# A change to a kernel

A Trainium2 kernel in raw Bass. Each change is traced through the code before it is run; then its result is given, and at the end why.

## The inputs

From the reference program:

~~~python
D_MODEL = 1024
BATCH = 1
SEQ = 512
DEPTH = 1
PLE_DIM = 256
HEAD_DIM = 64
A_Q_HEADS = 8
A_KV_HEADS = 2
A_GROUP = A_Q_HEADS // A_KV_HEADS
A_WINDOW = 128
B_HEADS = 8
B_PATTERNS = ((128, 1), (512, 4), (2048, 16))
N_HEADS_TOTAL = A_Q_HEADS + B_HEADS
A_Q = A_Q_HEADS * HEAD_DIM
A_KV = A_KV_HEADS * HEAD_DIM
B_W = B_HEADS * HEAD_DIM
D_IN = A_Q + 2 * A_KV + 3 * B_W
D_MIX = A_Q + B_W
D_FF = 2816
NUM_BUCKETS = 32
MAX_DISTANCE = 2048
BLOCK = 128
EPS = 1e-6
NEG_INF = -1e30
DEPTH_2 = 2
CTX_LEN = 256
GRID_W = 64
FOURIER_WIDTH = D_MODEL // 4
N_FOURIER_HEADS = 4
FOURIER_HEAD_DIM = FOURIER_WIDTH // N_FOURIER_HEADS
V_HEAD_DIM = 64
QK_NOPE_DIM = 64
QK_ROPE_DIM = 32
QK_HEAD_DIM = QK_NOPE_DIM + QK_ROPE_DIM
N_MLA_HEADS = (D_MODEL - FOURIER_WIDTH) // V_HEAD_DIM
MLA_WIDTH = N_MLA_HEADS * V_HEAD_DIM
Q_LORA_RANK = 384
KV_LORA_RANK = 128
MIX_WIDTH = FOURIER_WIDTH + MLA_WIDTH
IN_PROJ_WIDTH = FOURIER_WIDTH + Q_LORA_RANK + KV_LORA_RANK + QK_ROPE_DIM
def setup_inputs(seed=0):
    out = dict(first_inputs(seed))
    for name, value in second_inputs(seed + 1).items():
        if name != "x":
            out[name + "_2"] = value
    return out
def setup_inputs(seed=0):
    import zlib
    import numpy as np
    out = dict(_drawn_inputs(seed))
    spreads = {}
    factors = {'sinks': 8.0,
     'ffn2_pre_g': 2.878,
     'ffn2_post_g': 4.119,
     'ple_pre_g': 5.462,
     'ctx_2': 7.904,
     'c_ctx_2': 2.847,
     'b_ada_2': 3.662,
     'g_mix_2': 8.0,
     'b_fourier_2': 8.0,
     'g_q_a_2': 8.0,
     'w_q_b_2': 3.04,
     'g_kv_a_2': 8.0,
     'g_ffn_2': 8.0,
     'b_dw_2': 8.0,
     'g_final_2': 2.829}
    for name, (base, spread) in spreads.items():
        noise = np.random.default_rng([zlib.crc32(name.encode()), seed]).standard_normal(out[name].shape)
        drawn = base * np.exp(spread * noise) if base else spread * noise
        out[name] = __import__('jax').numpy.asarray(drawn.astype(out[name].dtype))
    for name, factor in factors.items():
        out[name] = (out[name] * factor).astype(out[name].dtype)
    return out
~~~

## The kernel

This version passes the check below. Parts that the changes do not touch are left out, as marked.

~~~python
from contextlib import ExitStack
import math
import numpy as np
import concourse.bass as bass
from concourse import mybir
F32 = mybir.dt.float32
F32R = mybir.dt.float32r
ALU = mybir.AluOpType
ACT = mybir.ActivationFunctionType
AX_X = mybir.AxisListType.X
P = 128
D = 1024
KD = D // P
TL, TC = 512, 256
# ... lines 15 to 25 left out
MLA_H, NOPE, ROPE = 12, 64, 32
MLA_SCALE = (NOPE + ROPE) ** -0.5
NMOD = 48
# ... lines 29 to 65 left out
class Cols:
    def __init__(self):
        self.at, self.n = {}, 0
    def add(self, name, tiles):
        self.at[name] = self.n
        self.n += tiles
# ... lines 72 to 80 left out
class Role:
    def __init__(self, sem, primed=0):
        self.sem, self.n, self.primed = sem, primed, primed
# ... lines 84 to 87 left out
class Span:
    def __init__(self, sem, base):
        self.sem, self.base = sem, base
    def on(self, k):
        v = self.base + k + 1
        return self.sem, max(v, 0) if isinstance(v, int) else v
# ... lines 94 to 103 left out
def build(nc, d):
    ctx = ExitStack()
    with ctx:
# ... lines 107 to 109 left out
        def sb(name, shape, dt=F32, at=None):
            size = int(np.prod(shape[1:])) * 4
            if at is None:
                at = place["next"]
                place["next"] += (size + 31) // 32 * 32
                assert place["next"] <= top, name
            return nc.alloc_sbuf_tensor_at(name, shape, dt, offset=at)
        KB = 1024
# ... lines 118 to 120 left out
        mod = sb("mod", [P, 2, NMOD, 2])
        gains = sb("gains", [P, 2, 2, 2, KD])
# ... lines 123 to 130 left out
        cx = sb("cx", [P, KD, TC])
# ... lines 132 to 136 left out
        XN = place["next"]
        xnh = sb("xnh", [P, KD, TL], F32R)
        xnl = sb("xnl", [P, KD, TL], F32R)
        HM = place["next"]
        hmh = sb("hmh", [P, KF, TL], F32R)
        hml = sb("hml", [P, KF, TL], F32R)
        SH = place["next"]
# ... lines 144 to 152 left out
        rstd = sb("rstd", [P, TL], at=SH)
        tmp = sb("tmp", [P, 2, TL], at=SH + 2 * KB)
        nt = dict(sq=sb("nt_sq", [P, 4, TL], at=HM + 60 * KB), rstd=rstd, tmp=tmp)
        nt_r2 = dict(nt, rstd=r2)
        fsb = sb("fsb", [P, 4, TL], at=XN)
        pn_ffn = dict(sq=sb("pf_sq", [P, 4, TL], at=XN + 8 * KB), rstd=rstd, tmp=tmp)
        pn_hm = dict(sq=sb("ph_sq", [P, 4, TL], at=HM + 48 * KB), rstd=rstd, tmp=tmp)
        f_hm = sb("f_hm", [P, KD, TL], at=HM + 72 * KB)
# ... lines 161 to 169 left out
        kh = sb("kh", [P, 10, TL], F32R, at=HM + 32 * KB)
        kl = sb("kl", [P, 10, TL], F32R, at=HM + 52 * KB)
        vh = sb("vh", [P, 4, 6 * 192], F32R, at=HM + 72 * KB)
        vl = sb("vl", [P, 4, 6 * 192], F32R, at=HM + 90 * KB)
        vt1 = sb("vt1", [P, TL], at=AR)
        sp = [sb(f"sp{i}", [P, 1280], at=at) for i, at in enumerate((AR, HM + 108 * KB))]
# ... lines 176 to 181 stand in the diff
        q2 = sb("q2", [96, MLA_H, TL], at=HM)
        k2 = sb("k2", [96, MLA_H, TL + TC], at=HM + 24 * KB)
        v2 = sb("v2", [P, 6, MLA_H * HD], at=HM + 60 * KB)
        qst2 = sb("qst2", [96, 2, TL], at=HM + 78 * KB)
        p2 = sb("p2", [P, 2, TL + TC], at=HM + 82 * KB)
        pt2 = sb("pt2", [P, 2, TL + TC], at=SH)
# ... lines 188 to 201 left out
        ps = ctx.enter_context(nc.psum_tensor("ps", [P, 8, TL], F32))
# ... lines 203 to 211 left out
        s_block2 = sem("block2_loads")
# ... lines 213 to 234 left out
        def col(name, n=0):
            return cols[:, bass.ds(COLS.at[name] + n, 1)]
# ... lines 237 to 255 left out
        def ring_act(e, base, n, evac=lambda j, i: None):
            def step(j, i):
                e.wait_ge(*used.on(base + BODY * i + j))
                evac(j, i)
                split_hi(e, base + j + HL, i)
            units(e, n, BODY, step)
        def ring_dve(e, base, n, evac=lambda j, i: None):
# ... lines 263 to 278 left out
        def dense(e, out, w, acts, T, kb=KD, wait_k=None):
# ... lines 280 to 295 left out
        class Setup:
            LOADS = 6
            def __init__(self):
                self.const = r["const"].span(4)
                self.negs = r["negs"].span(1)
                self.silu = r["silu_c"].span(1)
                self.first = None
                self.mm, self.relx = r["tab_mm"].span(1), r["relx"].span(1)
                self.tsb = r["tab_sb"].span(1)
# ... lines 305 to 346 left out
            def pe(self, e):
                e.wait_ge(*self.const.on(3))
# ... lines 349 to 357 left out
            def dve(self, e):
                self.wait(e)
                for s in range(RAW):
                    for n in range(4 * s, 4 * s + 4):
                        self.first.dve_scaled(e, n)
                    split_lo(e, s)
            def dve_rest(self, e):
                for s in range(RAW, HL):
                    split_lo(e, s)
                e.tensor_scalar(negs[:], negs[:], -1.0, None, ALU.mult).then_inc(self.negs.sem, 1)
        class Norm:
            def __init__(self, srcs, ready, T, dim, t, gain=None, shift=None, outs=None, plain=None, bank=4, order=None):
# ... lines 370 to 381 left out
            def act_squares(self, e, first=0, last=None):
                for n in range(first, self.n if last is None else last):
                    self.ready(e, n)
                    if n >= 4:
                        e.wait_ge(*self.ss.on(n - 4))
                    e.activation(self.t["sq"][:, n % 4, 0:self.T], self.srcs[n], ACT.Square).then_inc(self.sq.sem, 1)
            def pe_stats(self, e, first=0, last=None):
                for n in range(first, self.n if last is None else last):
                    e.wait_ge(*self.sq.on(n))
                    e.matmul(ps[:, self.bank, 0:self.T], ones[:], self.t["sq"][:, n % 4, 0:self.T], start=n == 0,
                             stop=n == self.n - 1, skip_group_check=True).then_inc(self.ss.sem, 1)
            def act_std(self, e, half=False):
                e.wait_ge(*self.ss.on(self.n - 1))
                f = 4.0 if half else 1.0
                e.activation(self.t["rstd"][:, 0:self.T], ps[:, self.bank, 0:self.T], ACT.Sqrt,
                             scale=f / self.dim, bias=eps[:, int(half):int(half) + 1]).then_inc(self.std.sem, 1)
            def dve_rstd(self, e):
                e.wait_ge(*self.std.on(0))
                e.reciprocal(self.t["rstd"][:, 0:self.T], self.t["rstd"][:, 0:self.T]).then_inc(self.rs.sem, 1)
            def act_scaled(self, e, first=0, last=None):
                for at in range(first, self.n if last is None else last):
                    n = self.order[at]
                    self.ready(e, n)
                    e.activation(self.outs[0][:, n, :], self.srcs[n], ACT.Copy, scale=self.gain(n)).then_inc(self.hi.sem, 1)
                    if at >= 4:
                        e.wait_ge(*self.ss.on(at - 4))
                    e.activation(self.t["sq"][:, at % 4, :], self.srcs[n], ACT.Square).then_inc(self.sq.sem, 1)
            def dve_scaled(self, e, at):
                n = self.order[at]
                e.wait_ge(*self.hi.on(at))
# ... lines 412 to 438 stand in the diff
                    e.scalar_tensor_tensor(out=self.plain[:, n, 0:self.T], in0=self.srcs[n], scalar=self.gain(n),
                                           in1=self.t["rstd"][:, 0:self.T], op0=ALU.mult,
                                           op1=ALU.mult).then_inc(self.out.sem, 1)
        class Modulation:
            def __init__(self, l):
                self.l, self.first = l, take("ada", NMOD)
                self.prod, self.prod_d = r["prod"].span(NMOD), r["prod_d"].span(NMOD)
                self.acc = r["mod_acc"].span(2 * NMOD)
                self.mod, self.gain = r["mod"].span(1), r["gain"].span(4)
            def pool(self, e):
                e.wait_ge(*setup.silu.on(0))
                def tile(j, i):
                    a = 2 * i + j
                    e.wait_ge(ada_full[j], 16 * (self.first // 2 + 1) + 16 * i)
                    e.wait_ge(*self.acc.on(2 * a - 2))
                    e.tensor_tensor(prod[:], ada[:, j, :], silu_c[:, 0, :], ALU.mult).then_inc(self.prod.sem, 1)
                units(e, NMOD, 2, tile)
            def dve(self, e, a, slot):
                e.wait_ge(*self.prod.on(a))
                e.tensor_tensor(ada[:, slot, :], ada[:, slot, :], silu_c[:, 1, :], ALU.mult).then_inc(self.prod_d.sem, 1)
            def act(self, e, a, slot):
                for v, (done, p_) in enumerate(((self.prod, prod[:]), (self.prod_d, ada[:, slot, :]))):
                    e.wait_ge(*done.on(a))
                    e.activation(p_, p_, ACT.Copy, accum_out=mod[:, self.l, bass.ds(a, 1), v]).then_inc(self.acc.sem, 1)
            def finish(self, e):
                e.wait_ge(*self.acc.on(2 * NMOD - 1))
                l, c = self.l, COLS.at[f"b_ada{self.l}"]
                e.tensor_tensor(mod[:, l], mod[:, l], cols[:, c:c + NMOD].unsqueeze(2).broadcast_to([P, NMOD, 2]),
                                ALU.add).then_inc(self.mod.sem, 1)
                e.wait_ge(*self.mod.on(0))
                for st in range(2):
                    for w, (g0, g) in enumerate(((8, "g_mix"), (32, "g_ffn"))):
                        c = COLS.at[f"{g}{l}"]
                        e.scalar_tensor_tensor(out=gains[:, l, st, w, :], in0=mod[:, l, g0:g0 + KD, st], scalar=1.0,
                                               in1=cols[:, c:c + KD], op0=ALU.add, op1=ALU.mult) \
                            .then_inc(self.gain.sem, 1)
        class Tiles:
            def __init__(self, units_):
                self.units = units_
            def on(self, n):
# ... lines 479 to 492 stand in the diff
                if host is not None:
                    self.host, host.guest = host, self.norm
            def act(self, e):
                if self is first_pre:
                    setup.act_rest(e)
                    self.norm.act_std(e)
                    return setup.act_conditioning(e)
                if self.late:
                    self.norm.act_scaled(e)
# ... lines 502 to 508 stand in the diff
            def pe(self, e):
                if self is first_pre:
                    setup.pe_rest(e)
                if self.late:
# ... lines 513 to 515 left out
                if not self.tiles:
                    e.wait_ge(*self.host.out.on(KD - 1))
            def dve(self, e):
                if self is first_pre:
                    setup.dve_rest(e)
                if self.stats:
                    self.norm.dve_rstd(e)
                if self.tiles and not self.late:
# ... lines 524 to 532 stand in the diff
                self.out = Tiles([(on_dve, order.index(n)) for n in range(KD)])
            def act(self, e):
                self.norm.act_squares(e, self.early)
                self.norm.act_std(e, self.half)
            def add(self, e, n):
                at = self.order.index(n)
                e.wait_ge(*self.upd.on(at))
                e.tensor_tensor(x[:, n, :], x[:, n, :], self.norm.t["tmp"][:, at % 2, :], ALU.add) \
                    .then_inc(self.out.units[n][0].sem, 1)
# ... lines 542 to 560 stand in the diff
        class GateUp:
            def __init__(self, T, pre, conv=None, mods=None):
                self.T, self.pre, self.xn, self.conv, self.mods = T, pre, pre.out, conv, mods
                if pre.late:
# ... lines 565 to 571 left out
            def pe(self, e):
# ... lines 573 to 584 left out
                if self.pre.late:
                    def first(j, i):
# ... lines 587 to 632 left out
            def dve(self, e):
                T = self.T
                def make_h(m, q, val):
                    e.wait_ge(*self.sil.on(m))
                    e.wait_ge(*self.h_lo.on(m - 2))
                    if self.conv is None:
                        e.tensor_tensor(hbuf[:, q, 0:T], sil[:, 0:T], val, ALU.mult).then_inc(self.h.sem, 1)
                    else:
                        e.scalar_tensor_tensor(out=hbuf[:, q, 0:T], in0=val, scalar=col(f"b_dw{self.conv}", m + KF),
                                               in1=sil[:, 0:T], op0=ALU.add, op1=ALU.mult).then_inc(self.h.sem, 1)
                def lo(m, q):
                    e.wait_ge(*self.h_hi.on(m))
                    dst = (slice(None), bass.ds(m, 1), slice(0, T))
                    e.tensor_tensor(hml[dst].rearrange("p a t -> p (a t)"), hbuf[:, q, 0:T],
                                    hmh[dst].rearrange("p a t -> p (a t)").bitcast(F32),
                                    ALU.subtract).then_inc(self.h_lo.sem, 1)
                def conv(j, m, q):
# ... lines 650 to 652 left out
                    for k, (o, s, w) in enumerate(((slice(1, T), slice(0, T - 1), f"w_dw0{l}"),
# ... lines 654 to 656 left out
                        e.scalar_tensor_tensor(out=y[:, q, o], in0=ps[:, j, s], scalar=col(w, m + off), in1=y[:, q, o],
                                               op0=ALU.mult, op1=ALU.add).then_inc(dn.sem, 1)
                def step(j, i):
# ... lines 660 to 663 left out
                    if j % 2 == 1:
                        if self.conv is None:
                            e.tensor_tensor(up[:], ps[:, j, :], r2[:], ALU.mult).then_inc(self.us.sem, 1)
# ... lines 667 to 676 left out
                    else:
                        if self.conv is None:
                            e.wait_ge(*self.sil.on(m - 1))
                            e.tensor_tensor(gate[:], ps[:, j, :], r2[:], ALU.mult).then_inc(self.gs.sem, 1)
# ... lines 681 to 683 left out
                if self.pre.late:
                    e.wait_ge(*self.pre.norm.rs.on(0))
                units(e, 2 * KF, BODY, step)
        class Down:
            guest = None
            SH = KF // 2
            def __init__(self, T, gu, stream=None, gate=None, x_role=None):
# ... lines 691 to 705 left out
            def bank(self, n):
# ... lines 707 to 751 left out
            def update(self, e, hf):
                xs, T = self.stream
# ... lines 754 to 773 left out
        class Ffn:
            def __init__(self, l, pre_gain, post_gain, ready, post, order=tuple(range(KD))):
# ... lines 776 to 783 left out
                srcs = [fsb[:, n, :] if n < 4 else ps[:, n - 4, :] for n in range(KD)]
                self.post = down.post = PostNorm(srcs, f_ready, pn_ffn, lambda n: col(post_gain, n), True, 4, order)
            def pe(self, e):
                self.pre.pe(e)
                self.gu.pe(e)
                self.down.pe(e)
                self.post.pe(e)
            def act(self, e):
                self.pre.act(e)
                self.gu.act(e)
                self.down.act(e)
                self.post.act(e)
            def dve(self, e):
                self.pre.dve(e)
                self.gu.dve(e)
                self.down.dve(e)
                self.post.dve(e)
            def pool(self, e):
                self.gu.pool(e)
        class Attention:
            def __init__(self, heads, tt, tiles, q, k, v, qst, p, pt, mix, dk, scale, ready, q0=0, kslot=None,
# ... lines 805 to 933 left out
            def act(self, e):
                n = self.heads * self.tt
                for u in range(n + 2):
                    if u >= 2:
                        self.copy_rest(e, u - 2)
                    if u < n:
                        self.exponents(e, u)
        class MixTurn:
            def __init__(self, mix, n, tt, outs, ready):
                self.mix, self.n, self.tt = mix, n, tt
                self.outs, self.ready = outs, ready
                self.mm, self.hi, self.out = r["mt_mm"].span(n), r["mt_hi"].span(n), r["mt"].span(n)
# ... lines 946 to 953 left out
            def act(self, e):
                T = self.tt * P
                for c in range(self.n):
                    e.wait_ge(*self.mm.on(c))
                    e.activation(self.outs[0][:, c, 0:T], ps[:, c % 4, 0:T], ACT.Copy).then_inc(self.hi.sem, 1)
            def dve(self, e):
                T = self.tt * P
                for c in range(self.n):
                    e.wait_ge(*self.hi.on(c))
                    e.tensor_tensor(self.outs[1][:, c, 0:T], ps[:, c % 4, 0:T],
                                    self.outs[0][:, c, 0:T].bitcast(F32), ALU.subtract).then_inc(self.out.sem, 1)
        class Mixer1:
            EARLY, N, H, STEPS = 5, len(IN1), 16, 18
            BANKS = ((7,), (5,), (2,), (7,), (5,), (2,), (5,), (7,), (2, 5), (2, 5), (7, 5), (7, 5), (7,), (5,), (7,), (7,),
# ... lines 968 to 971 left out
            def __init__(self, xn):
# ... lines 973 to 998 left out
            def order(self, h):
# ... lines 1000 to 1004 left out
            def keys(self, h, qt):
                first = max(qt - 1, 0) if h < 8 else 0
                return first, (qt + 1 - first) * P
            def s_ap(self, h, qt):
                _, n = self.keys(h, qt)
                bank, at = (qt // 2, 256 * (qt % 2)) if h < 8 else ((1, 384), (2, 0), (1, 0), (0, 0))[qt]
# ... lines 1011 to 1014 left out
            def st(self, what, h, qt):
# ... lines 1016 to 1047 left out
            def scores(self, e, h):
# ... lines 1049 to 1055 left out
                for u, qt, bank_done in self.order(h):
                    if h > 0:
                        e.wait_ge(*self.cmb.on(bank_done - 4))
                    first, n = self.keys(h, qt)
# ... lines 1060 to 1064 left out
            def turn(self, e, h):
# ... lines 1066 to 1073 left out
                for b, width in enumerate(self.PT_GROUPS[b_head]):
                    if h > 0 and b < len(self.PT_GROUPS[int(h - 1 >= 8)]):
                        e.wait_ge(*self.lo.on(self.group(h - 1, b)))
                    for kt in range(4):
                        if not lo_col <= at[kt] < lo_col + width:
                            continue
                        for qt in range(kt, 4 if b_head else min(kt + 2, 4)):
                            first, _ = self.keys(h, qt)
# ... lines 1082 to 1086 left out
            def values(self, e, h):
                b_head, side = int(h >= 8), h % 2
# ... lines 1089 to 1126 left out
            def act_in(self, e, s):
                kind, j = IN1[s]
                e.wait_ge(*used.on(self.base + s))
                bank = self.BANKS[s][0]
# ... lines 1131 to 1197 left out
            def dve_in(self, e, s):
                kind, j = IN1[s]
                e.wait_ge(*used.on(self.base + s))
                bank, hi0 = self.BANKS[s][0], self.hi0[s]
# ... lines 1202 to 1208 left out
                elif kind == "k":
                    for side in range(2):
                        a = slice(HD * side, HD * side + HD)
                        e.wait_ge(*self.in_hi.on(hi0 + 2 * side + 1))
                        for half in range(2):
                            e.scalar_tensor_tensor(out=kl[HD * half:HD * half + HD, 2 * j + side, :], in0=ps[a, bank, :],
                                                   scalar=col("b_in", 8 + j)[a], in1=kh[a, 2 * j + side, :].bitcast(F32),
                                                   op0=ALU.add, op1=ALU.subtract).then_inc(self.in_lo.sem, 1)
# ... lines 1217 to 1224 left out
            def combine(self, e, h):
# ... lines 1226 to 1228 left out
                for u, qt, bank_done in self.order(h):
                    first, n = self.keys(h, qt)
                    at, g0 = self.p_at(h, qt), (3 - qt + first) * P
                    e.wait_ge(*self.S.on(bank_done))
                    e.tensor_tensor_reduce(out=sp[h % 2][:, at:at + n], in0=self.s_ap(h, qt), in1=strip[h % 2][:, g0:g0 + n],
                                           scale=-0.125, scalar=negs[:, h:h + 1], op0=ALU.add, op1=ALU.min,
                                           accum_out=self.st(0, h, qt)).then_inc(self.cmb.sem, 1)
# ... lines 1236 to 1238 left out
            def turned_lo(self, e, h):
                lo_col = 0
                for b, width in enumerate(self.PT_GROUPS[int(h >= 8)]):
                    e.wait_ge(*self.hi.on(self.group(h, b)))
                    e.tensor_tensor(self.pt(h, 1, lo_col, width), ps[:, 3 + b, 0:width],
                                    self.pt(h, 0, lo_col, width).bitcast(F32), ALU.subtract) \
                        .then_inc(self.lo.sem, 1)
# ... lines 1246 to 1271 left out
            def pool(self, e):
# ... lines 1273 to 1281 left out
                for h in range(self.H):
                    e.wait_ge(*self.rinv.on(h))
                    for qt in range(4):
                        _, n = self.keys(h, qt)
                        p_ = sp[h % 2][:, self.p_at(h, qt):self.p_at(h, qt) + n]
                        e.tensor_scalar(p_, p_, stat[:, 2, h % 2, qt:qt + 1], None, ALU.mult).then_inc(self.scl.sem, 1)
                    if h + 2 < 8:
                        self.sink_columns(e, h + 2)
        class OutProj:
            guest = post = None
            def __init__(self, T, acts, ready, stream=None, gate=None, x_role=None):
                self.T, self.acts, self.ready, self.stream, self.gate = T, acts, ready, stream, gate
                self.base = take("slabs", KD)
                self.out = r["ev_a"].span(KD) if gate is None else r[x_role].span(KD)
# ... lines 1296 to 1327 left out
            def dve(self, e):
                if self.gate is None:
                    return ring_dve(e, self.base, KD)
                xs, T = self.stream
                def evac(j, i):
                    n = BODY * i + j
                    xa = xs[:, bass.ds(n, 1), 0:T].rearrange("p a t -> p (a t)")
                    e.scalar_tensor_tensor(out=xa, in0=ps[:, j, 0:T], scalar=self.gate(n), in1=xa, op0=ALU.mult,
                                           op1=ALU.add).then_inc(self.out.sem, 1)
                ring_dve(e, self.base, KD, evac)
                if self.guest is not None:
# ... lines 1339 to 1345 stand in the diff
                self.sg, self.y = r["sg"].span(KD), r["y"].span(KD)
                self.p_hi, self.p_lo = r["p_hi"].span(1), r["p_lo"].span(1)
            def pe(self, e):
                for n in range(KD):
# ... lines 1350 to 1352 left out
                    if n == 0:
                        dense_and_sums(e, ps[:, 0, :], slab(self.base), self.pre).then_inc(used.sem, 1)
# ... lines 1355 to 1360 stand in the diff
                    for n in range(4):
                        e.wait_ge(*self.gs.on(4 + n))
# ... lines 1363 to 1368 left out
            def act(self, e):
                e.wait_ge(*self.mods.gain.on(3))
                for dst, src in ((cx, d["ctxT"]), (rope, d["rope"])):
                    e.dma_start(dst[:], src).then_inc(s_block2, 16)
                e.dma_start(p_raw[:], d["pT"]).then_inc(s_pload, 16)
                for n in range(KD):
                    e.wait_ge(*self.gs.on(n))
                    e.activation(sg[:, n, :], sg[:, n, :], ACT.Sigmoid).then_inc(self.sg.sem, 1)
                    split_hi(e, self.base + n + HL)
# ... lines 1378 to 1384 stand in the diff
                    e.wait_ge(*used.on(self.base + n))
                    e.tensor_tensor(sg[:, n, :], ps[:, n % 4, :], r2[:], ALU.mult).then_inc(self.gs.sem, 1)
                    split_lo(e, self.base + n + HL)
# ... lines 1388 to 1394 stand in the diff
                        else:
# ... lines 1396 to 1405 stand in the diff
                self.first = 0 if full else 5
                self.fin_hi, self.fin = r["fin_hi"].span(self.tt if full else 0), r["fin"].span(self.tt if full else 0)
# ... lines 1408 to 1410 left out
            def cq_ready(self, e, c):
                e.wait_ge(*self.cq.on(c if self.full else 0))
# ... lines 1413 to 1418 stand in the diff
                    w = slab(s)
                    if k < 2:
# ... lines 1421 to 1427 left out
                    else:
                        if self.full:
# ... lines 1430 to 1437 stand in the diff
                    if k == 1:
                        for t in range(self.tt):
                            e.activation(finh[:, t, :], ps[:, t, 0:256], ACT.Copy).then_inc(self.fin_hi.sem, 1)
# ... lines 1441 to 1446 stand in the diff
                    s = self.base + k - self.first
                    e.wait_ge(*used.on(s))
                    if k == 1:
                        for t in range(self.tt):
                            e.wait_ge(*self.fin_hi.on(t))
# ... lines 1452 to 1457 stand in the diff
                    rotary_add(e, out, 0, T, self.rot, 0, self.kr)
                else:
# ... lines 1460 to 1464 left out
        def rotary(e, out, bank, slot, T, rot):
            e.tensor_tensor(rt2[64:96, slot, 0:T], ps[96:128, bank, 0:T], rope[96:128, 0:T], ALU.mult).then_inc(rot.sem, 1)
            e.tensor_tensor(out, ps[64:96, bank, 0:T], rope[64:96, 0:T], ALU.mult).then_inc(rot.sem, 1)
        def rotary_add(e, out, slot, T, rot, n, done):
            e.wait_ge(*rot.on(n + 1))
            e.tensor_tensor(out, out, rt2[64:96, slot, 0:T], ALU.add).then_inc(done.sem, 1)
        class Fourier:
            def __init__(self, l, T, inp, nq, nkv):
# ... lines 1473 to 1478 left out
            def pe(self, e):
                T, tt = self.T, self.tt
                e.wait_ge(*self.inp.fin.on(tt - 1))
                e.wait_ge(*self.inp.kr.on(0))
# ... lines 1483 to 1554 left out
        class NormOnly:
            def __init__(self, norm):
                self.norm = norm
            def act(self, e):
                self.norm.act_squares(e)
                self.norm.act_std(e)
                self.norm.act_hi(e)
            def pe(self, e):
                self.norm.pe_stats(e)
            def dve(self, e):
                self.norm.dve_rstd(e)
                self.norm.dve_tiles(e)
        class QProj:
            def __init__(self, T, norm, rotate, four):
                self.T, self.norm, self.rotate, self.four = T, norm, rotate, four
                self.base = take("slabs", MLA_H // 2)
                self.a = r["ev_a"].span(MLA_H)
                self.v = r["q_add"].span(MLA_H if rotate else 0)
                self.rot = r["rot"].span(2 * MLA_H if rotate else 0)
# ... lines 1574 to 1610 left out
        class KVProj:
            guest = None
            def __init__(self, T, norm, key0, after=None):
                self.T, self.tt, self.norm, self.key0, self.after = T, T // P, norm, key0, after
                self.base = take("slabs", 2)
                n = MLA_H // 2 + self.tt
                self.vt = r["vt"].span(self.tt)
                self.a, self.v = r["ev_a"].span(n), r["ev_d"].span(n)
            def pe(self, e):
                T = self.T
                e.wait_ge(*self.norm.out.on(0))
                if self.after is not None:
                    e.wait_ge(*self.after.a.on(MLA_H - 1))
                    if self.after.rotate:
                        e.wait_ge(*self.after.rot.on(2 * MLA_H - 1))
# ... lines 1626 to 1638 left out
                for t in range(self.tt):
                    last = MLA_H // 2 + t - 2 if t >= 2 else (5 if t == 0 else 3)
                    e.wait_ge(*self.a.on(last))
                    e.wait_ge(*self.v.on(last))
# ... lines 1643 to 1686 left out
        class Final:
            def __init__(self, ready):
                self.norm = Norm([x[:, n, :] for n in range(KD)], ready, TL, D, nt, lambda n: col("g_final", n),
                                 plain=yout)
            def act(self, e):
                self.norm.act_squares(e)
                self.norm.act_std(e)
                for n in range(KD):
                    e.wait_ge(*self.norm.out.on(n))
                    e.dma_start(d["out"][:, n, :], yout[:, n, :]).then_inc(s_out, 16)
                e.wait_ge(s_out, 16 * KD)
            def pe(self, e):
                self.norm.pe_stats(e)
            def dve(self, e):
                self.norm.dve_rstd(e)
                self.norm.dve_plain(e)
# ... lines 1703 to 1709 stand in the diff
                self.norm = NormOnly(nk)
                self.kv = KVProj(TC, nk, TL)
            def pe(self, e):
                self.pre.pe(e)
                self.inp.pe(e)
                self.norm.pe(e)
                self.kv.pe(e)
            def act(self, e):
                self.pre.act(e)
                self.inp.act(e)
                self.norm.act(e)
                self.inp.act_spread(e)
                self.kv.act(e)
            def dve(self, e):
                self.pre.dve(e)
                self.inp.dve(e)
# ... lines 1726 to 1735 stand in the diff
                          lambda n: col(f"g_q{l}", n), zero, (cnh, cnl))
                nk = Norm([cq[:, 3, 0:T]], lambda e, n: inp.cq_ready(e, 3), T, P, nt2, lambda n: col(f"g_kv{l}", n),
                          zero, (cnh[:, 3:4, :], cnl[:, 3:4, :]), bank=7)
                four = self.four = Fourier(l, T, inp, nq, nk)
                qp = self.qp = QProj(T, nq, st == 0, four)
# ... lines 1741 to 1746 left out
                def ready(e):
# ... lines 1748 to 1757 left out
                    e.wait_ge(*four.four.on(1))
                    e.wait_ge(*turn.out.on(5))
                acts = [(xnh[:, k, 0:T], xnl[:, k, 0:T]) for k in range(2)] + \
# ... lines 1761 to 1767 stand in the diff
                self.kv.pe(e)
                self.att.pe(e)
# ... lines 1770 to 1776 stand in the diff
                self.kv.act(e)
                self.att.act(e)
# ... lines 1779 to 1785 stand in the diff
                self.kv.dve(e)
                self.att.dve(e)
# ... lines 1788 to 1791 left out
                self.att.pool(e)
        class LatentFfn:
# ... lines 1794 to 1800 stand in the diff
                self.pre.pe(e)
                self.gu.pe(e)
                self.down.pe(e)
            def act(self, e):
                self.pre.act(e)
                self.gu.act(e)
                self.down.act(e)
            def dve(self, e):
                self.pre.dve(e)
                self.gu.dve(e)
                self.down.dve(e)
# ... lines 1812 to 1814 left out
        after = lambda sp: (lambda e, n: e.wait_ge(*sp.on(n)))
        ffn1 = Ffn(0, "ffn1_pre_g", "ffn1_post_g", lambda e, n: e.wait_ge(x_full[n // 2], 16), None)
        first_pre = ffn1.pre
        setup.first = first_pre.norm
# ... lines 1819 to 1822 left out
        f_tiles = [f_hm[:, n, :] for n in range(KD)]
        post1 = outp.post = PostNorm(f_tiles, after(outp.out), pn_hm, lambda n: col("attn_post_g", n), False, KD, sums=KD - 1)
# ... lines 1825 to 1832 stand in the diff
        c_kv = Keys(1, after(c_ffn.down.out), host=x_ffn0.down)
        x_mix1 = Mixer(1, 0, after(x_ffn0.down.out), host=c_kv.kv)
        x_ffn1 = LatentFfn(1, 0, x_mix1.out.out)
        last = Final(after(x_ffn1.down.out))
# ... lines 1837 to 1866 left out
        def _(e):
# ... lines 1868 to 1871 left out
            outp.pe(e)
            post1.pe(e)
# ... lines 1874 to 1880 stand in the diff
            x_ffn0.pe(e)
            c_kv.pe(e)
            x_mix1.pe(e)
            x_ffn1.pe(e)
            last.pe(e)
        @block.scalar
        def _(e):
# ... lines 1888 to 1891 left out
            outp.act(e)
            post1.act(e)
# ... lines 1894 to 1900 stand in the diff
            x_ffn0.act(e)
            c_kv.act(e)
            x_mix1.act(e)
            x_ffn1.act(e)
            last.act(e)
        @block.vector
        def _(e):
# ... lines 1908 to 1911 left out
            outp.dve(e)
            post1.dve(e)
# ... lines 1914 to 1920 stand in the diff
            x_ffn0.dve(e)
            c_kv.dve(e)
            x_mix1.dve(e)
            x_ffn1.dve(e)
            last.dve(e)
# ... lines 1926 to 1946 left out
    T = (TL, TC)[st]
# ... lines 1948 to 2035 left out
~~~

## The check

Each version is built for the chip and then run in the instruction-level simulator with its race detector on. The run must end, and the outputs must be finite and agree with the reference within bounds. A version can fail by a data race, a semaphore race, a deadlock, NaN or inf, wrong values, a read of memory that it has not written, or a refusal by the build. The simulator fills memory that was never written with NaN and refuses most reads of bytes that still belong to an earlier tile.

## Change 1, to the kernel above

~~~diff
--- before.py
+++ after.py
@@ -176,6 +176,8 @@
         strip = [sb(f"strip{i}", [P, TL], at=at) for i, at in enumerate((AR + 5 * KB, HM + 113 * KB))]
         assert HM + 115 * KB <= top
         sg = sb("sg", [P, KD, TL], at=HM)
+        f_e = sb("f_e", [P, KD, TL], at=HM + 20 * KB)
+        nt_c = dict(sq=nt["sq"], rstd=sb("rstd_c", [P, TC], at=HM + 104 * KB), tmp=sb("tmp_c", [P, 2, TC], at=HM + 105 * KB))
         p_raw = sb("p_raw", [P, 2, TL], at=HM + 36 * KB)
         ph = sb("ph", [P, 2, TL], F32R, at=HM + 40 * KB)
         pl = sb("pl", [P, 2, TL], F32R, at=HM + 44 * KB)
@@ -412,27 +414,28 @@
                 e.scalar_tensor_tensor(out=self.outs[1][:, n, :], in0=self.srcs[n], scalar=self.gain(n),
                                        in1=self.outs[0][:, n, :].bitcast(F32), op0=ALU.mult,
                                        op1=ALU.subtract).then_inc(self.out.sem, 1)
-            def act_hi(self, e):
-                for n in range(self.n):
+            def act_hi(self, e, first=0, last=None):
+                for n in range(first, self.n if last is None else last):
                     e.wait_ge(*self.tmp.on(n))
                     e.activation(self.outs[0][:, n, 0:self.T], self.t["tmp"][:, n % 2, 0:self.T], ACT.Identity,
                                  bias=self.shift(n)).then_inc(self.hi.sem, 1)
-            def dve_tiles(self, e):
+            def dve_tiles(self, e, first=0, last=None):
+                last = self.n if last is None else last
                 e.wait_ge(*self.rs.on(0))
                 def lo(n):
                     e.wait_ge(*self.hi.on(n))
                     e.scalar_tensor_tensor(out=self.outs[1][:, n, 0:self.T], in0=self.t["tmp"][:, n % 2, 0:self.T],
                                            scalar=self.shift(n), in1=self.outs[0][:, n, 0:self.T].bitcast(F32),
                                            op0=ALU.add, op1=ALU.subtract).then_inc(self.out.sem, 1)
-                for n in range(self.n):
+                for n in range(first, last):
                     if n >= 2:
                         e.wait_ge(*self.out.on(n - 2))
                     e.scalar_tensor_tensor(out=self.t["tmp"][:, n % 2, 0:self.T], in0=self.srcs[n],
                                            scalar=self.gain(n), in1=self.t["rstd"][:, 0:self.T],
                                            op0=ALU.mult, op1=ALU.mult).then_inc(self.tmp.sem, 1)
-                    if n >= 1:
+                    if n > first:
                         lo(n - 1)
-                lo(self.n - 1)
+                lo(last - 1)
             def dve_plain(self, e):
                 e.wait_ge(*self.rs.on(0))
                 for n in range(self.n):
@@ -479,14 +482,14 @@
                 sp, k = self.units[n]
                 return sp.on(k)
         class PreNorm:
-            def __init__(self, stream, ready, gain, shift, post=None, std_free=lambda e: None, host=None, whole=False,
-                         late=False):
+            def __init__(self, stream, ready, gain, shift, post=None, host=None, whole=False, late=False,
+                         t=None, bank=4):
                 xs, T = stream
                 self.late = late
                 self.norm = Norm([xs[:, n, 0:T] for n in range(KD)], ready, T, D,
-                                 nt_r2 if late else pn_ffn if whole else nt, gain, shift, (xnh, xnl),
-                                 order=post.order if late and post else None)
-                self.out, self.std_free = self.norm.out, std_free
+                                 t or (nt_r2 if late else pn_ffn if whole else nt), gain, shift, (xnh, xnl),
+                                 bank=bank, order=post.order if late and post else None)
+                self.out = self.norm.out
                 self.stats, self.tiles = host is None, not whole
                 if late and post is not None:
                     post.next = self.norm
@@ -502,7 +505,6 @@
                     return self.norm.act_std(e)
                 if self.stats:
                     self.norm.act_squares(e)
-                    self.std_free(e)
                     self.norm.act_std(e)
                 if self.tiles:
                     self.norm.act_hi(e)
@@ -524,9 +526,9 @@
                     self.norm.dve_tiles(e)
         class PostNorm:
             def __init__(self, srcs, ready, t, gain, half, early=0, order=tuple(range(KD)),
-                         sums=0):
+                         sums=0, bank=4):
                 self.sums = sums
-                self.norm = Norm(srcs, ready, TL, D, t, gain)
+                self.norm = Norm(srcs, ready, TL, D, t, gain, bank=bank)
                 self.half, self.early, self.gain, self.order, self.next = half, early, gain, order, None
                 self.upd = r["upd"].span(KD)
                 on_dve = r["x"].span(KD)
@@ -542,19 +544,21 @@
             def pe(self, e):
                 self.norm.pe_stats(e, self.sums)
             def dve(self, e):
+                self.norm.dve_rstd(e)
+                self.updates(e)
+            def updates(self, e, first=0, last=KD):
                 m = self.norm
-                m.dve_rstd(e)
                 e.wait_ge(*m.rs.on(0))
-                for at, n in enumerate(self.order):
+                for at, n in list(enumerate(self.order))[first:last]:
                     if at >= 2:
                         e.wait_ge(*self.out.on(self.order[at - 2]))
                     e.scalar_tensor_tensor(out=m.t["tmp"][:, at % 2, :], in0=m.srcs[n], scalar=self.gain(n),
                                            in1=m.t["rstd"][:], op0=ALU.mult, op1=ALU.mult).then_inc(self.upd.sem, 1)
-                    if at >= 1:
+                    if at > first:
                         self.add(e, self.order[at - 1])
                     if at >= 2 and self.next is not None:
                         self.next.dve_scaled(e, at - 2)
-                self.add(e, self.order[KD - 1])
+                self.add(e, self.order[last - 1])
                 if self.next is not None:
                     self.next.dve_scaled(e, KD - 2)
                     self.next.dve_scaled(e, KD - 1)
@@ -1339,7 +1343,7 @@
                     self.guest.dve_rstd(e)
         class Embed:
             def __init__(self, pre, mods):
-                self.pre, self.mods = pre, mods
+                self.pre, self.mods, self.guest = pre, mods, None
                 self.gs = r["gs"].span(KD)
                 self.base = take("slabs", 10)
                 self.e = r["e"].span(6)
@@ -1355,6 +1359,10 @@
                         self.pre.norm.pe_stats(e, KD - 1)
                     else:
                         dense(e, ps[:, n % 4, :], slab(self.base + n), (xnh, xnl), TL).then_inc(used.sem, 1)
+                    if n == 3:
+                        self.guest.pe_stats(e, 0, 4)
+                    if n == 5:
+                        self.guest.pe_stats(e, 4)
                 e.wait_ge(*self.p_lo.on(0))
                 for s in range(2):
                     e.wait_ge(*lo_done.on(self.base + KD + s))
@@ -1378,7 +1386,15 @@
                     if n == 3:
                         e.wait_ge(s_pload, 16)
                         e.activation(ph[:], p_raw[:], ACT.Copy).then_inc(self.p_hi.sem, 1)
-                ring_act(e, self.base + KD, 2)
+                    if n == 2:
+                        self.guest.act_squares(e, 0, 4)
+                    if n == 4:
+                        self.guest.act_squares(e, 4)
+                    if n == 6:
+                        self.guest.act_std(e)
+                for s in range(2):
+                    self.guest.act_hi(e, 4 * s, 4 * s + 4)
+                    ring_act(e, self.base + KD + s, 1)
             def dve(self, e):
                 e.wait_ge(*self.pre.norm.rs.on(0))
                 for n in range(KD):
@@ -1388,7 +1404,10 @@
                     if n == 3:
                         e.wait_ge(*self.p_hi.on(0))
                         e.tensor_tensor(pl[:], p_raw[:], ph[:].bitcast(F32), ALU.subtract).then_inc(self.p_lo.sem, 1)
+                    if n == 6:
+                        self.guest.dve_rstd(e)
                 for s in range(2):
+                    self.guest.dve_tiles(e, 4 * s, 4 * s + 4)
                     for n in range(4):
                         if n < 3:
                             e.wait_ge(*self.e.on(3 * s + n))
@@ -1396,10 +1415,11 @@
                             e.wait_ge(*used.on(self.base + KD + s))
                         if s == 0:
                             e.wait_ge(*self.sg.on(4 * s + n))
-                        e.tensor_tensor(f_hm[:, 4 * s + n, :], sg[:, 4 * s + n, :], ps[:, n, :], ALU.mult) \
+                        e.tensor_tensor(f_e[:, 4 * s + n, :], sg[:, 4 * s + n, :], ps[:, n, :], ALU.mult) \
                             .then_inc(self.y.sem, 1)
                     split_lo(e, self.base + KD + s + HL)
         class LatentIn:
+            side = None
             def __init__(self, T, xn, key0, rotate, full):
                 self.T, self.tt, self.xn, self.key0, self.rotate, self.full = T, T // P, xn, key0, rotate, full
                 self.base = take("slabs", 7 if full else 2)
@@ -1413,6 +1433,8 @@
             def pe(self, e):
                 T, acts = self.T, (xnh, xnl)
                 by_k = lambda kb: e.wait_ge(*self.xn.on(kb))
+                if self.side is not None:
+                    e.wait_ge(*emb.y.on(5))
                 for k in range(self.first, 7):
                     s = self.base + k - self.first
                     e.wait_ge(*lo_done.on(s))
@@ -1430,8 +1452,13 @@
                             e.wait_ge(*self.fin.on(0))
                         mm = dense(e, ps[:, 0, 0:T], w, acts, T)
                     mm.then_inc(used.sem, 1)
+                    if self.side is not None and k < 2:
+                        e.wait_ge(*emb.y.on(KD - 1))
+                        self.side.norm.pe_stats(e, 4 * k, 4 * k + 4)
             def act(self, e):
                 T = self.T
+                if self.side is not None:
+                    self.side.norm.act_squares(e, 0, 4)
                 for k in range(self.first, 7):
                     s = self.base + k - self.first
                     e.wait_ge(*used.on(s))
@@ -1441,6 +1468,10 @@
                     if 2 <= k < 6:
                         e.activation(cq[:, k - 2, 0:T], ps[:, (5, 6, 7, 4)[k - 2], 0:T], ACT.Copy).then_inc(self.cq.sem, 1)
                     split_hi(e, s + HL)
+                    if self.side is not None and k == 0:
+                        self.side.norm.act_squares(e, 4)
+                    if self.side is not None and k == 1:
+                        self.side.norm.act_std(e)
             def dve(self, e):
                 T = self.T
                 for k in range(self.first, 7):
@@ -1452,6 +1483,10 @@
                             e.tensor_tensor(finl[:, t, :], ps[:, t, 0:256], finh[:, t, :].bitcast(F32),
                                             ALU.subtract).then_inc(self.fin.sem, 1)
                     split_lo(e, s + HL)
+                    if self.side is not None and k == 1:
+                        self.side.norm.dve_rstd(e)
+                    if self.side is not None and 2 <= k < 6:
+                        self.side.updates(e, 2 * k - 4, 2 * k - 2)
                 out = k2[64:96, 0, self.key0:self.key0 + T]
                 if self.rotate:
                     rotary(e, out, 0, 0, T, self.rot)
@@ -1703,7 +1738,7 @@
         class Keys:
             def __init__(self, l, x_ready, host):
                 self.pre = PreNorm((cx, TC), x_ready, lambda n: gains[:, l, 1, 0, n:n + 1], lambda n: mod[:, l, n, 1:2],
-                                   None, lambda e: None, host, True)
+                                   None, host, True)
                 inp = self.inp = LatentIn(TC, self.pre.out, TL, False, False)
                 nk = Norm([cq[:, 3, 0:TC]], lambda e, n: inp.cq_ready(e, 3), TC, P, nt2, lambda n: col(f"g_kv{l}", n),
                           lambda n: col("zero", n), (cnh[:, 3:4, :], cnl[:, 3:4, :]), bank=7)
@@ -1726,10 +1761,11 @@
                 self.norm.dve(e)
                 self.kv.dve(e)
         class Mixer:
-            def __init__(self, l, st, x_ready, std_free=lambda e: None, host=None):
+            def __init__(self, l, st, x_ready, host=None, pre=None):
                 T, xs, key0 = ((TL, x, 0), (TC, cx, TL))[st]
-                self.pre = PreNorm((xs, T), x_ready, lambda n: gains[:, l, st, 0, n:n + 1],
-                                   lambda n: mod[:, l, n, st:st + 1], None, std_free, host)
+                self.own_pre = pre is None
+                self.pre = pre or PreNorm((xs, T), x_ready, lambda n: gains[:, l, st, 0, n:n + 1],
+                                          lambda n: mod[:, l, n, st:st + 1], None, host)
                 inp = self.inp = LatentIn(T, self.pre.out, key0, st == 0, True)
                 zero = lambda n: col("zero", n)
                 nq = Norm([cq[:, c, 0:T] for c in range(3)], lambda e, n: inp.cq_ready(e, n), T, 3 * P, nt,
@@ -1761,7 +1797,8 @@
                     [(m2h[:, k, 0:T], m2l[:, k, 0:T]) for k in range(6)]
                 self.out = OutProj(T, acts, mixed, (xs, T), lambda n: mod[:, l, bass.ds(16 + n, 1), st], ("x", "cx")[st])
             def pe(self, e):
-                self.pre.pe(e)
+                if self.own_pre:
+                    self.pre.pe(e)
                 self.inp.pe(e)
                 self.four.pe(e)
                 self.qp.pe(e)
@@ -1770,7 +1807,8 @@
                 self.turn.pe(e)
                 self.out.pe(e)
             def act(self, e):
-                self.pre.act(e)
+                if self.own_pre:
+                    self.pre.act(e)
                 self.inp.act(e)
                 self.four.act(e)
                 self.qp.act(e)
@@ -1779,7 +1817,8 @@
                 self.turn.act(e)
                 self.out.act(e)
             def dve(self, e):
-                self.pre.dve(e)
+                if self.own_pre:
+                    self.pre.dve(e)
                 self.inp.dve(e)
                 self.four.dve(e)
                 self.qp.dve(e)
@@ -1794,7 +1833,7 @@
             def __init__(self, l, st, x_done, host=None, whole=False):
                 T, xs = ((TL, x), (TC, cx))[st]
                 self.pre = PreNorm((xs, T), lambda e, n: e.wait_ge(*x_done.on(n)), lambda n: gains[:, l, st, 1, n:n + 1],
-                                   lambda n: mod[:, l, 24 + n, st:st + 1], None, lambda e: None, host, whole)
+                                   lambda n: mod[:, l, 24 + n, st:st + 1], None, host, whole)
                 self.gu = GateUp(T, self.pre, conv=l)
                 self.down = Down(T, self.gu, (xs, T), lambda n: mod[:, l, 40 + n, st:st + 1], ("x", "cx")[st])
             def pe(self, e):
@@ -1825,8 +1864,13 @@
         ffn2 = Ffn(1, "ffn2_pre_g", "ffn2_post_g", after(post1.out), post1, (4, 5, 6, 7, 0, 1, 2, 3))
         pre2 = PreNorm((x, TL), after(ffn2.post.out), lambda n: col("ple_pre_g", n), lambda n: col("zero", n), ffn2.post, late=True)
         emb = Embed(pre2, ffn2.gu.mods)
-        post2 = PostNorm(f_tiles, after(emb.y), pn_hm, lambda n: col("ple_post_g", n), False)
-        c_mix = Mixer(0, 1, lambda e, n: e.wait_ge(s_block2, 32), lambda e: e.wait_ge(*post2.out.on(KD - 1)))
+        c_pre = PreNorm((cx, TC), lambda e, n: e.wait_ge(s_block2, 32), lambda n: gains[:, 0, 1, 0, n:n + 1],
+                        lambda n: mod[:, 0, n, 1:2], t=nt_c, bank=5)
+        emb.guest = c_pre.norm
+        post2 = PostNorm([f_e[:, n, :] for n in range(KD)], after(emb.y), pn_hm, lambda n: col("ple_post_g", n), False,
+                         bank=3)
+        c_mix = Mixer(0, 1, None, pre=c_pre)
+        c_mix.inp.side = post2
         x_mix0 = Mixer(0, 0, after(post2.out), host=c_mix.out)
         c_ffn = LatentFfn(0, 1, c_mix.out.out, host=x_mix0.out)
         x_ffn0 = LatentFfn(0, 0, x_mix0.out.out, host=c_ffn.down, whole=True)
@@ -1874,7 +1918,6 @@
             ffn2.pe(e)
             pre2.pe(e)
             emb.pe(e)
-            post2.pe(e)
             c_mix.pe(e)
             x_mix0.pe(e)
             c_ffn.pe(e)
@@ -1894,7 +1937,6 @@
             ffn2.act(e)
             pre2.act(e)
             emb.act(e)
-            post2.act(e)
             c_mix.act(e)
             x_mix0.act(e)
             c_ffn.act(e)
@@ -1914,7 +1956,6 @@
             ffn2.dve(e)
             pre2.dve(e)
             emb.dve(e)
-            post2.dve(e)
             c_mix.dve(e)
             x_mix0.dve(e)
             c_ffn.dve(e)
~~~

### Trace

1. Hunks in order.
- `f_e` at HM+20K, 16 KiB; `nt_c` with sq at HM+60K, `rstd_c` at HM+104K (1 KiB), `tmp_c` at HM+105K (2 KiB).
- `act_hi` and `dve_tiles` take ranges.
- `PreNorm` loses `std_free`, gains `t` and `bank`. `act` loses its call.
- `PostNorm` gains `bank`, and `updates(first, last)` is split from `dve`.
- `Embed` hosts a guest norm: PE stats after n=3 and 5, ACT squares at 2 and 4, std at 6, DVE rstd at 6, tiles around the s loop. `y` goes to `f_e`.
- `LatentIn` hosts `side` (post2): squares, stats, std, rstd, updates spread over k.
- `Keys`, `Mixer`, `LatentFfn` arguments follow; `c_pre` uses bank 5, post2 bank 3; the three `post2` calls are removed.

2. Address map. hmh and hml take 44 KiB each, so SH is HM+88K. In Embed: sg 0..16, f_e 20..36, p_raw 36..40, ph 40..44, pl 44..48, nt sq 60..68. post2's sq is 48..56. No overlap among these. rstd and tmp are HM+88..94. `rstd_c` and `tmp_c` are 104..107, below sp1 at 108 and beyond vl's start at 90, whose mixer has ended. What lines 144 to 152 put at SH+16K, r2 among the candidates, is left out.

3. Does f_e or the guest's sq overwrite live hidden tiles? Both lie over hmh/hml of ffn2. The first guest square comes after `e.wait_ge(*self.gs.on(n))` with n=2, which follows `used.on(base+2)`. PE finishes matmuls in program order, so the Down reads are over. Closed for both buffers.

4. Embed cross waits. PE finishes dense 3, then `pe_stats(e, 0, 4)` needs squares 0..3. ACT issues those at n=2 after gs(2), which needs dense 2, and after the DMA count 32. ACT n=3 waits gs(3), converts p. ACT n=4 needs gs(4) from dense 4, then squares 4..7 need ss(0..3), which PE did after dense 3. PE n=5 stats then get squares 4..7. ACT n=6 needs gs(6), so dense 6 is behind the stats; std waits ss(7). DVE n=6 incs gs(6), does split_lo against ACT's split_hi issued before the std, then waits std. No cycle.

5. Tail of Embed. DVE after n=7 runs `dve_tiles(e, 0, 4)`: tmp0, tmp1, lo0, tmp2 after out0, lo1, tmp3 after out1, lo2, lo3. ACT `act_hi(0,4)` waits tmp0..3 and sits before `ring_act` for base+8. For s=1, tile 4 waits out(2), tile 5 waits out(3), then lo4. The condition `n > first` skips a second lo3. DVE's split_lo for s=0 needs ACT's ring step, which needs used(base+8); PE produces it from p_lo and banks already drained. ACT's second act_hi needs DVE after that split_lo. It advances.

6. `ring_act(e, ..., 1)` depends on `units`, which is left out. The old call passed 2; whether a trip count of 1 is handled is not printed. The index base+BODY*i+j with i=j=0 is right for each s.

7. May c_pre overwrite xnh/xnl while Embed's dense reads them? DVE passed `used.on(base+7)` before the first tmp; ACT's hi waits tmp(0). The s matmuls read ph and pl. Ordered.

8. cx, gains and mod: ACT waits gain(3), then `s_block2` at 32, the sum of both DMAs (16 each), hence no partial count can satisfy it. DVE reads cx only behind rs, std, ss, sq. Ordered through ACT.

9. The s=1 product waits no sg(4..7) itself. DVE's split_lo of s=0 and the lo tiles wait ACT work issued after all sigmoids, so the order holds.

10. Banks. Guest stats in bank 5: ffn2's evacuation to fsb precedes its post norm sums, which PE awaited. Std reads bank 5 in Embed; PE rewrites it at k=2 of LatentIn after xn, which follows rs. LatentIn k=0,1 write banks 0 and 1 (tt=2): the last reads are y(4), y(5), met by `e.wait_ge(*emb.y.on(5))`. Stats in bank 3 follow `emb.y.on(KD - 1)`, whose product n=3 was the last reader. k=2..5 use 5,6,7,4 and k=6 uses 0. Bank 3 is read by std at k=1, with no PE write there until Fourier, which waits kr, behind rs. `start=n == 0` clears bank 3's bits first.

11. Side waits in LatentIn. ACT squares 0..3 before k=0 need y(0..3). PE: dense 0, wait y(7), stats 0..3. ACT k=0: used, split_hi, squares 4..7 with ss(0..3). PE dense 1, stats 4..7. ACT k=1: fin_hi, split_hi, std. DVE k=1: fin, split_lo, rstd. No engine waits on something placed behind itself.

12. Updates at k=2,3,4,5 are (0,2),(2,4),(4,6),(6,8). In (2,4): at=2 waits out(0), writes tmp slot 0, at=3 waits out(1), then add 2, finally add 3. All eight x tiles are added once. `self.next` of post2 is None, as no late norm names it. ffn2 and post1 use defaults, so their sequence is the old one.

13. The removed `std_free` kept c_pre's std from overwriting rstd under post2. c_pre now writes `rstd_c`. The next risk is nq, whose table is nt with the same rstd and tmp as post2. PE's Fourier waits `inp.kr.on(0)` before its work, and kr is raised by DVE after all updates, each scaled read confirmed by upd. If nq's sums are in Fourier after those waits, its std is ordered; those lines are unseen, but the kr wait stands at the head of `pe`.

14. f_e[3] is HM+26..28K, and k2[64:96, 0, 512:768] is HM+26..27K. The latter is written in `dve` after the k loop, behind the last update, each scaled read confirmed by upd, with ACT's square read awaited through rs. Closed. finh and cq are written at k=1..5 while f_e is still read; their addresses are left out. For sg, PE's y(7) wait before k=1 covers finh.

15. Spans. Count order follows construction: c_pre, then post2, then nq and nk. Run order of squares, sums, std, rs is c_pre in Embed, post2 in LatentIn, then the mixer's norms. Match. Positional arguments in `Keys` and `LatentFfn` drop exactly the one lambda; `Mixer` skips the pre it did not build. post2.out still feeds x_mix0.

16. Weighing: nothing printed fails. The riskiest new access is post2's bank 3 and f_e use inside LatentIn, closed by `e.wait_ge(*emb.y.on(KD - 1))` on PE and by kr before Fourier. Residual doubt lies in hidden placements at HM+104K and of cq and finh, and in `units` with one trip. The forecast is that the check will be passed.

Verdict before the run: it passes the check (chance of passing: 77 in 100).

### Result

The version passed the check. It also gave the right result on a Trainium2 chip.

## Why change 1 passed

A near version failed with a data race:

~~~text
PsumBankConflict: PSUM bank conflict (core 0): DVE READ(ps) and the earlier PE WRITE(ps) both use PSUM bank 0, partitions 0-31, and nothing orders them: the earlier instruction is PE instruction #4665 and engine DVE is only synchronized with PE instructions through #4638.
Prior Instruction I-3957 :  PE Matmult out=[dt.float32@ps_set:[[4096, 128], [1, 256]]] in=[dt.float32r@whi_63_set+256:[[4096, 128], [1, 256]], dt.float32r@xnl_67_set+512:[[4096, 128], [1, 128]]] start_tensor_calc=False stop_tensor_calc=False tile_size=(128, 128) tile_position=(0, 0) 
[cut]
~~~

From that version to this one:

~~~diff
--- before.py
+++ after.py
@@ -1434,4 +1434,6 @@
                 T, acts = self.T, (xnh, xnl)
                 by_k = lambda kb: e.wait_ge(*self.xn.on(kb))
+                if self.side is not None:
+                    e.wait_ge(*emb.y.on(5))
                 for k in range(self.first, 7):
                     s = self.base + k - self.first
~~~

`LatentIn.pe` starts by writing PSUM for the conditioning stream. The message's write goes to bank 0, 256 columns wide, with `xnl` at +512 (k-tile 1, first 128 tokens), so it is likely part of slab k=0. At that point DVE may still be in the second pass of `Embed.dve`, reading `ps[:, n, :]` for y(4) in bank 0 and y(5) in bank 1.

The other PE waits do not cover those reads. The normalized inputs come from `self.guest.dve_tiles(e, 4 * s, 4 * s + 4)`, which DVE issues before the s=1 products, so even the last tile's count can arrive before y(4). The wait `e.wait_ge(*emb.y.on(KD - 1))` comes after the k=0 matmuls.

The line that holds is `e.wait_ge(*emb.y.on(5))` before the loop. y counts 4*s+n, so reaching index 5 means banks 0 and 1 have been read; TC=256 gives tt=2, exactly those two banks. The near version differs only by this wait, and its message names a DVE read and a PE write in bank 0 with "nothing orders them". That the read is y(4) is likely. The rule, from the PSUM page of the Trainium skill and the message, is that two engines on one bank and quadrant must be ordered by semaphore. The near version was not shown run on a chip.

The trace in hindsight. The forecast was right. Step 10 decided it: it found that k=0 and 1 write banks 0 and 1, that y(4) and y(5) are their last readers, and quoted the wait on y(5). Step 16 ranked the bank 3 stats and the wait on KD - 1 highest, while the near run shows that bank 0 at k=0 needed a wait of its own. Steps 2, 6, 13 and 14 rested on left-out lines: the placement near HM+104K, `units` with one trip, the order inside Fourier, and the addresses of finh and cq together with the conditioning stream's key write. The result settles these for the simulator and for the reported chip run. Step 10's claims on who used bank 5 earlier and on bank 3 until Fourier also rested on unseen lines.

To carry over. When a norm's tiles are moved ahead of the last PSUM reads of the stage that hosts it, check that the next stage's first matmuls wait on those reads themselves, bank by bank, since waiting for the norm's outputs no longer implies them.
